# A change to a kernel

A Trainium2 kernel in raw Bass. Each change is traced through the code before it is run; then its result is given, and at the end why.

## The inputs

From the reference program:

~~~python
D_MODEL = 1024
BATCH = 1
SEQ = 256
DEPTH = 2
CHUNK = 64
Q_BLOCK = 128
MEM_LEN = 256
ROPE_THETA = 10000.0
NORM_EPS = 1e-6
D_FF = 2816
DIFF_HEADS = 4
DIFF_HEAD_DIM = 64
DIFF_V_DIM = 2 * DIFF_HEAD_DIM
SB_HEADS = 8
SB_HEAD_DIM = 64
A_QK_WIDTH = 2 * DIFF_HEADS * DIFF_HEAD_DIM
A_V_WIDTH = DIFF_HEADS * DIFF_V_DIM
B_WIDTH = SB_HEADS * SB_HEAD_DIM
AB_SPLITS = (A_QK_WIDTH, 2 * A_QK_WIDTH, 2 * A_QK_WIDTH + A_V_WIDTH,
             2 * A_QK_WIDTH + A_V_WIDTH + B_WIDTH, 2 * A_QK_WIDTH + A_V_WIDTH + 2 * B_WIDTH)
AB_IN_WIDTH = 2 * A_QK_WIDTH + A_V_WIDTH + 3 * B_WIDTH
AB_MIX_WIDTH = A_V_WIDTH + B_WIDTH
MLA_HEADS = 16
MLA_Q_RANK = 512
MLA_KV_RANK = 256
MLA_NOPE_DIM = 64
MLA_ROPE_DIM = 32
MLA_V_DIM = 64
MLA_QK_DIM = MLA_NOPE_DIM + MLA_ROPE_DIM
XM_HEADS = 4
XM_HEAD_DIM = 128
XM_WIDTH = XM_HEADS * XM_HEAD_DIM
N_EVEN = (DEPTH + 1) // 2
N_ODD = DEPTH // 2
HEAD_DIM = 64
GLA_HEADS = 4
GLA_WIDTH = GLA_HEADS * HEAD_DIM
GLA_GATE_RANK = 16
def setup_inputs(seed=0):
    out = dict(first_inputs(seed))
    for name, value in second_inputs(seed + 1).items():
        if name != "x":
            out[name + "_2"] = value
    return out
def setup_inputs(seed=0):
    import zlib
    import numpy as np
    out = dict(_drawn_inputs(seed))
    spreads = {}
    factors = {'ffn_norm': 3.277,
     'diff_q_norm': 4.822,
     'diff_k_norm': 4.705,
     'diff_subln': 4.989,
     'mla_q_norm': 8.0,
     'mla_kv_norm': 8.0,
     'mla_qk_norm_q': 8.0,
     'mla_qk_norm_k': 8.0,
     'xm_norm': 8.0,
     'xm_mem_norm': 8.0,
     'xm_q_norm': 8.0,
     'xm_k_norm': 8.0,
     'gla_b_a_2': 7.236,
     'gla_ln_w_2': 7.008,
     'gla_ln_b_2': 45.19,
     'rwkv_mu_vres_2': 4.369,
     'rwkv_w2_2': 8.0,
     'rwkv_a0_2': 8.0,
     'rwkv_v0_2': 8.0,
     'rwkv_k_k_2': 51.597,
     'rwkv_k_a_2': 5.782,
     'rwkv_ln_w_2': 8.0,
     'rwkv_ln_b_2': 46.97,
     'nsa_pos_k_2': 64.0,
     'nsa_pos_v_2': 61.286,
     'nsa_wk1_2': 5.961,
     'nsa_wk2_2': 5.705}
    for name, (base, spread) in spreads.items():
        noise = np.random.default_rng([zlib.crc32(name.encode()), seed]).standard_normal(out[name].shape)
        drawn = base * np.exp(spread * noise) if base else spread * noise
        out[name] = jnp.asarray(drawn.astype(out[name].dtype))
    for name, factor in factors.items():
        out[name] = (out[name] * factor).astype(out[name].dtype)
    return out
~~~

## The kernel

This version passes the check below. Parts that the changes do not touch are left out, as marked.

~~~python
import math
from contextlib import ExitStack
import numpy as np
import concourse.bass as bass
from concourse import mybir
F32 = mybir.dt.float32
I32 = mybir.dt.int32
F32R = mybir.dt.float32r
ALU = mybir.AluOpType
ACT = mybir.ActivationFunctionType
AX = mybir.AxisListType.X
MUL, ADD, SUB, MIN, MAX = ALU.mult, ALU.add, ALU.subtract, ALU.min, ALU.max
SHR = ALU.logical_shift_right
D = 1024
# ... lines 15 to 98 left out
    def up(self, engine, kind, key):
        name = kind + "_" + engine
        n = self.count[name] = self.count.get(name, 0) + 1
        if self.counting:
            assert (kind, key) not in self.value, (kind, key)
            self.value[kind, key] = (name, n)
        assert self.value[kind, key] == (name, n), (kind, key)
        return self.sem(name), 1
    def at(self, kind, key):
        if self.counting:
            return None, 0
        name, n = self.value[kind, key]
        return self.sem(name), n
class Counted:
    def then_inc(self, sem, n):
        return self
COUNTED = Counted()
class Engine:
    def __init__(self, K, name, e):
        self.K, self.name, self.e = K, name, e
# ... lines 119 to 121 left out
    def wait_ge(self, sem, n):
        if self.e is not None and self.covered.get(id(sem), 0) < n:
            self.e.wait_ge(sem, n)
            self.covered[id(sem)] = n
    def knows(self, sem, n):
        return self.e is not None and self.covered.get(id(sem), 0) >= n
    def up(self, kind, key):
        return self.K.S.up(self.name, kind, key)
    def then(self, ins, kind=None, key=None):
        if kind is None:
            self.n_own += 1
            sem, n = self.K.S.sem(self.own), self.n_own
            ins.then_inc(sem, 1)
        else:
            ins.then_inc(*self.up(kind, key))
            sem, n = self.K.S.at(kind, key)
        self.wait_ge(sem, n)
# ... lines 139 to 146 left out
    def act(self, out, x, func, **k):
        if self.e is None:
            return COUNTED
        if func in (ACT.Exp, ACT.Ln):
            self.exp_ln_table()
        elif func == ACT.Sigmoid:
            self.exp_ln = False
        return self.e.activation(out, x, func, **k)
# ... lines 155 to 162 left out
    def ts(self, out, a, s1, s2, op0, op1=None):
        if self.e is None:
            return COUNTED
        if op1 is None:
            return self.e.tensor_scalar(out, a, s1, None, op0)
        return self.e.tensor_scalar(out, a, s1, s2, op0, op1)
# ... lines 169 to 178 left out
    def cp(self, out, a):
        if self.e is None:
            return COUNTED
        if self.name == "act":
            return self.e.activation(out, a, ACT.Copy)
        return self.e.tensor_copy(out, a)
    def scaled(self, out, a, s):
        if self.name == "act":
            return self.act(out, a, ACT.Copy, scale=s)
        return self.ts(out, a, s, None, MUL)
# ... lines 189 to 218 left out
class Kern:
    def __init__(self, nc, ctx):
        self.nc, self.ctx, self.S = nc, ctx, Signals(nc, ctx)
# ... lines 222 to 224 left out
        self.x = make("x", 2 * D)[:, :].rearrange("p (k t) -> p k t", k=8)
        self.rows = make("rows", 768)
        self.squares, self.square, self.R = (self.rows[:, 256 * i:256 * i + 256] for i in range(3))
# ... lines 228 to 258 left out
    def at(self, kind, key):
        return self.S.at(kind, key)
# ... lines 261 to 302 left out
    def psum(self, key):
        return self.ps[self.where[key]]
# ... lines 305 to 310 left out
    def gain(self, stage):
        if stage[0] == "f":
            l, h = FFN_STAGES.index(stage) // 2, FFN_STAGES.index(stage) % 2
            return self.col(("ffn", stage), lambda I: I["ffn_norm"][l, h], D, "fix")
        l, n = int(stage[1]), "mix_norm" if stage[0] == "m" else "xm_norm"
        return self.col((n, l), lambda I: I[n][l], D, "one")
def bc(ap, n, at=1):
# ... lines 318 to 324 left out
    before = K.pairs[u.pair - NU] if u.pair >= NU else None
    old = K.units[u.n - RING] if u.n >= RING else None
    return (before is None or before.piece <= e.piece) and (old is None or old.pair is not None or old.piece <= e.piece)
def act_split(e, K):
# ... lines 329 to 332 left out
    e.act(u.his, u.src, ACT.Copy).then_inc(*e.up("split_hi", u.n))
# ... lines 334 to 354 left out
def rstd(e, K, out, ss, n, eps=EPS, scale=1.0, kind=()):
# ... lines 356 to 360 left out
    e.then(e.ts(a, ss, 1.0 / n, eps, MUL, ADD), *kind)
    e.then(e.ts(t.bitcast(I32), a.bitcast(I32), 1, None, SHR))
    e.then(e.ts(out.bitcast(I32), t.bitcast(I32), -1, 0x5F3759DF, MUL, ADD))
# ... lines 364 to 371 left out
def act_rms(e, K, name, src, tmp, ss, need):
# ... lines 373 to 376 left out
    e.act(tmp[:, 0, :], src[:, 0, :], ACT.Copy, scale=ss[:, 0:1]).then_inc(*e.up("normed", (name, 0)))
def dve_rms(e, K, name, src, tmp, ss, n, need):
# ... lines 379 to 383 left out
    e.ts(tmp[:, 1, :], src[:, 1, :], ss[:, 1:2], None, MUL).then_inc(*e.up("normed", (name, 1)))
def pe_turn(e, K, ring, name, src, g, need, g0=0):
# ... lines 386 to 393 left out
def evict_turn(e, K, name, dst, g, gain=None):
# ... lines 395 to 403 left out
def act_turn_split(e, K, name, x, g, gain=None):
    b3 = K.psum((name, g))[:, :].rearrange("p (k t) -> p k t", k=2)
    e.wait_ge(*K.at("turned", (name, g)))
    if gain is None:
        ins = e.act(x[0][:, 2 * g:2 * g + 2, :], b3, ACT.Copy)
    else:
        e.act(x[0][:, 2 * g, :], b3[:, 0, :], ACT.Copy, scale=gain[:, 2 * g:2 * g + 1])
        ins = e.act(x[0][:, 2 * g + 1, :], b3[:, 1, :], ACT.Copy, scale=gain[:, 2 * g + 1:2 * g + 2])
    ins.then_inc(*e.up("split_x", (name, g)))
def dve_turn_split(e, K, name, x, g, gain=None):
# ... lines 414 to 422 left out
def turn_split(e, K, name, x, g, gain=None):
    (act_turn_split if e.name == "act" else dve_turn_split)(e, K, name, x, g, gain)
def pe_lin(e, K, ring, name, x, w, k0, k1, kc, c0, m, need):
# ... lines 426 to 430 left out
    for k in range(k0, k1):
# ... lines 432 to 437 left out
        for tb in range(2):
            ts, o = slice(128 * tb, 128 * tb + 128), bk[tb][:, 0:m]
            e.mm(o, x[0][:, k, ts], u.hi(i), k == 0, False)
            e.mm(o, x[0][:, k, ts], u.lo(i), False, False)
            ins = e.mm(o, x[1][:, k, ts], u.hi(i), False, k == kc - 1)
# ... lines 443 to 447 left out
def evict_lin(e, K, name, dst, c, m, r=None):
# ... lines 449 to 495 left out
def evict_cols(e, K, name, dst, n=2, R=None):
    e.wait_ge(*K.at("summed", name))
    b = K.psum(name)[:, 0:256 * n].rearrange("p (k t) -> p k t", k=n)
    (e.cp(dst, b) if R is None else e.tt(dst, b, bc(R, n), MUL)).then_inc(*e.up("evicted", name))
# ... lines 500 to 503 left out
def pe_out(e, K, s, x, w, g, k0, k1, kc, need, parts=range(2)):
# ... lines 505 to 527 left out
def out_sum(K, s, j, n=1):
# ... lines 529 to 551 left out
def dve_x(e, K, s, j, add=None):
# ... lines 553 to 564 left out
        e.wait_ge(*K.x_at(s, j))
        x = K.x[:, j, :]
        if j == 0:
            e.then(e.tt(K.squares, x, x, MUL))
        else:
            e.then(e.tt(K.square, x, x, MUL), *(("squares", n) if j == 7 else ()))
            if j < 7:
                e.then(e.tt(K.squares, K.squares, K.square, ADD))
def x_need(K, s):
    return lambda k: [K.at("split_x", (s, k))]
def pe_column_sums(e, K, ring, name, sums):
    b = K.bank(e, ring, name)
    for n, xs in enumerate(sums):
        for tb in range(2):
            for i, x in enumerate(xs):
                ins = e.mm(b[:, 2 * n + tb:2 * n + tb + 1], x[:, 128 * tb:128 * tb + 128], K.onec, i == 0, i == len(xs) - 1,
                           free=True)
    ins.then_inc(*e.up("summed", name))
def pe_rows(e, K, ring, name, c, need):
    b = K.bank(e, ring, name)
    e.wait_ge(*need)
    for tb in range(2):
        ins = e.mm(b[:, 128 * tb:128 * tb + 128], c[:, tb:tb + 1].broadcast_to([128, 128]), K.ident, True, True)
    ins.then_inc(*e.up("summed", name))
def pe_rs(e, K, ring, s, i):
    if i == 0:
        e.wait_ge(*K.at("squares", s))
        pe_column_sums(e, K, ring, (s, "ss"), [[K.squares, K.square]])
    else:
        pe_rows(e, K, ring, (s, "R"), K.r, K.at("rstd", s))
def act_rs(e, K, s, i):
    if i:
        e.wait_ge(*K.at("summed", (s, "R")))
        e.cp(K.R, K.psum((s, "R"))[:, 0:256]).then_inc(*e.up("evicted", (s, "R")))
def dve_rs(e, K, s, i):
    if i == 0:
        e.wait_ge(*K.at("summed", (s, "ss")))
        rstd(e, K, K.r, K.psum((s, "ss"))[:, 0:2], D, kind=("evicted", (s, "ss"))).then_inc(*e.up("rstd", s))
def ln_area(K):
    a = [K.area(18432 + 256 * i, 256) for i in range(4)]
    return a + [K.area(19456, 2048, k=8, t=256)]
def ln_columns(K, s):
    n, l = ("ln1" if s[0] == "b" else "ln2"), (0 if s in ("b0", "f4") else 1)
    return [K.col((n + a, l), lambda I, a=a: I[n + "_" + a + "_2"][l], D, "fix") for a in "wb"]
def ln_eps(K):
    return K.const("ln_eps", lambda I: np.full((128, 1), 1e-5, np.float32), 1, "fix")
def centred(K, s, i):
    return K.at(*(("evicted", (s, "C")) if i == 7 else ("ln_centred", (s, i))))
def pe_ln(e, K, ring, s, what, i):
    half, dev, sq, M, squares = ln_area(K)
    if what == "lc":
        b = K.bank(e, ring, (s, "C"))
        e.wait_ge(*K.at("ln_half", s))
        e.mm(b[:, 0:256], K.onec.broadcast_to([128, 128]), half, True, True).then_inc(*e.up("summed", (s, "C")))
    elif what == "ls":
        b = [K.bank(e, OUT if s[0] == "b" else ring, (s, "lmean")), K.bank(e, ring, (s, "ls"))]
        first = ln_added(s)
        sums = [(0, dev)] if s[0] == "f" else [(0, 4), (0, 5)]
        sums += [(1, sq)] + [(n, k) for k in range(4, 8) for n in range(2) if k > first and (n or k > 5 or s[0] == "f")]
        end = [max(i for i, x in enumerate(sums) if x[0] == n) for n in range(2)]
        for i, (n, k) in enumerate(sums):
            start = i == min(m for m, x in enumerate(sums) if x[0] == n)
            if k is dev or k is sq:
                e.wait_ge(*K.at("ln_added", s))
            else:
                e.wait_ge(*(K.at("ln_squares", (s, k)) if n else centred(K, s, k)))
                k = squares[:, k, :] if n else K.x[:, k, :]
            ins = e.mm(b[n][:, 0:256], K.onec.broadcast_to([128, 128]), k, start, i == end[n])
            if i == end[n]:
                ins.then_inc(*e.up("summed", (s, ("lmean", "ls")[n])))
def ln_added(s):
    return 6 if s[0] == "f" else 3
def vector_norm(s, i):
    return AFTER[s] != "out" and i % 2 == 0
def act_ln(e, K, s, what, i):
    half, dev, sq, M, squares = ln_area(K)
    if what == "ld":
        e.exp_ln_table()
        e.wait_ge(*centred(K, s, i))
        e.act(squares[:, i, :], K.x[:, i, :], ACT.Square).then_inc(*e.up("ln_squares", (s, i)))
    elif what == "ls":
# ... lines 646 to 652 stand in the diff
        x = K.x[:, i, :]
        if vector_norm(s, i):
            e.wait_ge(*K.at("normed", (s, i)))
            e.cp(K.h_hi[:, i, :], x).then_inc(*e.up("split_hi", (AFTER[s], i)))
        else:
            e.wait_ge(*K.at("ln_scaled", (s, i)))
            if AFTER[s] != "out":
                e.act(K.h_hi[:, i, :], x, ACT.Identity, scale=w, bias=b).then_inc(*e.up("split_hi", (AFTER[s], i)))
            e.act(x, x, ACT.Identity, scale=w, bias=b).then_inc(*e.up("normed", (s, i)))
def dve_ln(e, K, s, what, i):
    half, dev, sq, M, squares = ln_area(K)
    x = K.x
    if what == "ld":
        e.wait_ge(*K.at("summed", (s, "C")))
        e.wait_ge(*K.at("evicted", (s, "x", last_of(s, i))))
# ... lines 668 to 677 stand in the diff
    elif what == "lx":
        if i < 8:
            e.wait_ge(*K.at("ln_rstd", s))
            e.wait_ge(*K.at("ln_shifted", (s, i)))
            e.tt(x[:, i, :], x[:, i, :], K.R, MUL).then_inc(*e.up("ln_scaled", (s, i)))
            if i + SHIFTED < 8:
                dve_shift(e, K, s, i + SHIFTED)
            if vector_norm(s, i):
                w, b = (c[:, i:i + 1] for c in ln_columns(K, s))
                e.wait_ge(*K.at("ln_scaled", (s, i)))
                e.ts(x[:, i, :], x[:, i, :], w, b, MUL, ADD).then_inc(*e.up("normed", (s, i)))
        if i and AFTER[s] != "out":
            k = i - 1
            e.wait_ge(*K.at("split_hi", (AFTER[s], k)))
            e.wait_ge(*K.at("normed", (s, k)))
# ... lines 693 to 699 stand in the diff
    half, dev, sq, M, squares = ln_area(K)
    x = K.x
    if what == "x" and 0 < i < 4:
        for k in (0, 1) if i == 1 else (i,):
            e.wait_ge(*K.at("evicted", (s, "x", last_of(s, k))))
        e.then(e.tt(half, x[:, 0, :] if i == 1 else half, x[:, i, :], ADD), *(("ln_half", s) if i == 3 else ()))
    elif what == "ld" and 0 < i <= ln_added(s):
        for k in (0, 1) if i == 1 else (i,):
            e.wait_ge(*centred(K, s, k))
            e.wait_ge(*K.at("ln_squares", (s, k)))
        if s[0] == "f":
            e.tt(dev, x[:, 0, :] if i == 1 else dev, x[:, i, :], ADD)
        e.then(e.tt(sq, squares[:, 0, :] if i == 1 else sq, squares[:, i, :], ADD), *(("ln_added", s) if i == ln_added(s) else ()))
def ln_pieces(s, out):
    p, d = [], [("ld", i) for i in range(8)]
    for j in range(8):
        p += out[j] if s[0] == "f" or j != 5 else []
        p += [("x", j)]
        if j == 4:
            p += [("lc", 0)] + (out[5] if s[0] == "b" else []) + d[0:5]
        elif j > 4:
            p += [d[j]]
    warm = [("warm", 0)] * (12 if s == "f4" else 0)
    return p + [("ls", 0)] + warm + [("lm", 0)] + [("lx", i) for i in range(9)]
LN = ("lc", "ld", "ls", "lm", "lx")
DOWN = ((0, 8), (8, 16), (16, 22))
class Ffn:
    kind = "ffn"
    def __init__(self, K, stage):
        self.stage, self.i = stage, FFN_STAGES.index(stage)
        i = self.i
        self.second = i >= 4
        self.work = [[K.f_work[:, 1024 * a + 256 * j:1024 * a + 256 * j + 256] for a in range(3)] for j in range(4)]
        self.half = [K.f_work[:, 256 * j:256 * j + 256] for j in range(2)]
        if self.second:
            l = i - 4
            self.wg, self.wu, self.wd = (lambda I, n=n: I["ffn_w_%s_2" % n][l] for n in ("gate", "up", "down"))
        else:
            l, h = i // 2, i % 2
            self.wg, self.wu, self.wd = (lambda I, n=n: I["ffn_w_" + n][l, h] for n in ("gate", "up", "down"))
    def order(self, engine):
        hi, lo = [("split_hi", 0)] * 2, [("split_lo", 0)] * 2
        out = [] if self.stage != "f0" else ([("warm", 0)] * 9 + x_order(range(2)) + hi + x_order((2,)) + lo + x_order(range(3, 6))
                                             + hi + x_order((6,)) + lo + x_order((7, 8)))
        p = lambda *pieces: list(pieces)
        gate = lambda j, h, *then: [("gate", (j, h))] + list(then)
        if self.second:
            for j in range(3):
                out += self.steady(j)
        else:
            out += gate(0, 0) + gate(0, 1, ("rs", 0)) + gate(1, 0, ("sum", (0, 0))) + gate(1, 1, ("sum", (0, 1)))
            out += gate(2, 0, ("sum", (1, 0)), ("rs", 1), ("scale", 0))
            out += gate(2, 1, ("root", 0), ("sum", (1, 1)), ("scale", 1), ("prod", 0))
            out += gate(3, 0, ("hi", 0), ("root", 1), ("sum", (2, 0)), ("scale", 2), ("prod", 1))
            out += gate(3, 1, ("hi", 1), ("root", 2), ("sum", (2, 1)), ("sum", (3, 0)), ("scale", 3), ("prod", 2))
            out += gate(4, 0, ("hi", 2), ("root", 3), ("sum", (3, 1)), ("prod", 3), ("sum", (4, 0)), ("scale", 4))
            out += gate(4, 1, ("hi", 3), ("root", 4), ("sum", (4, 1)), ("prod", 4))
        for j in range(3 if self.second else 5, 22):
            out += self.steady(j)
            if self.stage == "f0" and j in (6, 10):
                out += p(("mem", int(j == 10)))
        out += p(("hi", 21))
        down = [[("down", (j, n)) for n in range(3)] for j in range(8)]
        down[0:2] = [down[0][0:2] + down[1][0:2] + down[0][2:], down[1][2:]]
        if self.second:
            return out + ln_pieces(self.stage, down)
        return out + sum((down[j] + [("add", j)] for j in range(8)), []) + [("add", 8)]
    def steady(self, j):
        return ([("gate", (j, 0))] + ([("hi", j - 1)] if j else []) + [("sum", (j, 0)), ("scale", j),
                ("gate", (j, 1)), ("root", j), ("sum", (j, 1)), ("prod", j)])
def pe_ffn(e, K, F, what, i):
    s = F.stage
    if what == "gate":
        j, side = i
        if F.second and j < 2:
            if i == (0, 0):
                pe_first_gates(e, K, F)
            return
        halves = [side] if j else [0, 1] if side == 0 else []
        per = 4 if (s, j) == ("f0", 0) else 8
# ... lines 780 to 841 left out
def act_ffn(e, K, F, what, i):
# ... lines 843 to 862 left out
    elif what == "hi":
        e.wait_ge(*K.at("product", (s, i)))
        e.act(K.f_hi[:, i, :], F.work[i % 4][2], ACT.Copy).then_inc(*e.up("split_f", (s, i)))
# ... lines 866 to 888 left out
def dve_ffn(e, K, F, what, i):
# ... lines 890 to 899 left out
    elif what == "scale" and not F.second:
        g = F.work[i % 4][0]
        e.wait_ge(*K.at("evicted", (s, i, 0)))
        e.wait_ge(*K.at("evicted", (s, "R")))
        e.tt(g, g, K.R, MUL).then_inc(*e.up("scaled", (s, i)))
# ... lines 905 to 913 left out
    elif what == "add":
        def add():
            o, t, x = dve_half(e, K, F, i)
            e.then(e.stt(t, o, 0.5, K.R, MUL, MUL))
# ... lines 918 to 973 left out
def act_attn(e, K, A, u, step):
    st = A.stats[u]
    if step == 0:
        e.wait_ge(*K.at("maxima", (A.name, u)))
        src = K.psum((A.name, u, "s"))
        for q in range(2):
            c = slice(256 * q, 256 * q + 256)
            ins = e.act(A.s(u)[:, c], src[:, c], ACT.Exp, bias=st[:, q:q + 1], accum_out=st[:, 2 + q:3 + q],
# ... lines 982 to 989 left out
def dve_attn(e, K, A, u, step):
# ... lines 991 to 996 left out
    elif step == 1:
        e.wait_ge(*K.at("evicted", (A.name, u, "s")))
        e.then(e.rec(st[:, 4:6], st[:, 2:4]))
        for q in range(2):
            x = A.s(u)[:, 256 * q:256 * q + 256]
            ins = e.ts(x, x, st[:, 4 + q:5 + q], None, MUL)
# ... lines 1003 to 1014 left out
    def __init__(self, K, name, q, k, v, mask, bufs, stats, lanes, ready, free, gate=None, factor=None):
# ... lines 1016 to 1066 left out
def act_pairs(e, K, A, j, step):
    a = A.before(j)
    if step == 0:
        for p in range(2):
# ... lines 1071 to 1077 left out
            e.act(A.s(j, p)[:, 0:256], src[:, 0:256], ACT.Exp, bias=m[:, 1:2], scale=f[1], accum_out=n[:, 1:2])
            e.act(A.s(j, p)[:, 256:384], src[:, 256:384], ACT.Exp, bias=m[:, 0:1], scale=f[0], accum_out=n[:, 0:1]).then_inc(
# ... lines 1080 to 1086 left out
def dve_pairs(e, K, A, j, step):
# ... lines 1088 to 1100 left out
    elif step == 1:
# ... lines 1102 to 1108 left out
        for p in range(2):
            x = A.s(j, p)
            e.ts(x[:, 0:256], x[:, 0:256], r[:, 2 * p + 1:2 * p + 2], None, MUL)
            e.ts(x[:, 256:384], x[:, 256:384], r[:, 2 * p:2 * p + 1], None, MUL).then_inc(*e.up("scaled", (A.name, j, p)))
# ... lines 1113 to 1123 left out
    assert all(next(it, None) is None for it in its.values()), (stage, engine)
    return out
def merge(*lists):
    at = sorted(((n + 0.5) / len(xs), k, n) for k, xs in enumerate(lists) for n in range(len(xs)))
# ... lines 1128 to 1132 left out
def dve_head_norm(e, K, name, x, sq, ss, gain, d, scale, need, kind="normed"):
# ... lines 1134 to 1137 left out
    e.then(rstd(e, K, ss, ss, d, scale=scale))
# ... lines 1139 to 1147 left out
    return (K.const((n, d), lambda I, i=i: rope_table(d, i), 2 * d, area).rearrange("p (t d) -> p t d", t=2)
            for i, n in enumerate(("cos", "sin")))
# ... lines 1150 to 1165 left out
def dve_mem(e, K, i):
    if i:
        e.wait_ge(*K.at("summed", ("mem", "ss")))
        rstd(e, K, K.rm, K.psum(("mem", "ss"))[:, 0:2], D, kind=("evicted", ("mem", "ss"))).then_inc(*e.up("rstd", "mem"))
def pool_mem(e, K, i):
    if i == 0:
        M = Memory(K)
        e.wait_ge(K.S.sem("loaded_m"), 16)
        e.then(e.tt(M.squares, M.T[:, 0, :], M.T[:, 0, :], MUL))
        for k in range(1, 8):
            e.then(e.tt(M.square, M.T[:, k, :], M.T[:, k, :], MUL))
            e.then(e.tt(M.squares, M.squares, M.square, ADD), *(("squares", "mem") if k == 7 else ()))
class CrossKv:
    def __init__(self, K, l):
# ... lines 1180 to 1187 left out
        self.mgain = K.col(("xmm", l), lambda I: I["xm_mem_norm"][l], D, "one")
# ... lines 1189 to 1200 left out
def act_ck(e, K, V, i):
    if i == 0:
# ... lines 1203 to 1205 left out
        for k in range(8):
            e.act(K.m[0][:, k, :], V.mem[:, k, :], ACT.Copy, scale=V.mgain[:, k:k + 1]).then_inc(*e.up("split_mh", (V.name, k)))
# ... lines 1208 to 1234 left out
        self.K, self.stage, self.l = K, stage, int(stage[1])
# ... lines 1236 to 1278 left out
        K.released[u.n] = ("summed", (s, "q", 3))
# ... lines 1280 to 1299 left out
def act_cross(e, K, T, what, i):
# ... lines 1301 to 1306 left out
    elif what == "nq":
        e.wait_ge(*K.at("evicted", (s, "ms")))
        e.then(e.act(T.ms, T.ms, ACT.Ln, scale=1.0 / 128, bias=T.eps))
        e.act(T.ms, T.ms, ACT.Exp, scale=-0.5).then_inc(*e.up("rsqrt", s))
# ... lines 1311 to 1453 left out
def act_diff(e, K, T, h, step):
    n = h % 2
    if step == 0:
        for p in range(2):
# ... lines 1458 to 1462 left out
            e.act(x[:, 0:256], src[:, 0:256], ACT.Exp, bias=m[:, 1:2], scale=f[:, 1:2], accum_out=sums[:, 1:2])
            e.act(x[:, 256:384], src[:, 256:384], ACT.Exp, bias=m[:, 0:1], scale=f[:, 0:1], accum_out=sums[:, 0:1]).then_inc(
# ... lines 1465 to 1475 left out
    elif step == 3:
# ... lines 1477 to 1479 left out
        e.then(e.act(T.f[n], K.psum(("diff", h, "ss"))[:, 0:256], ACT.Ln, scale=-1.0 / 128, bias=T.eps), "evicted",
               ("diff", h, "ss"))
        e.act(T.f[n], T.f[n], ACT.Exp, scale=-0.5, bias=T.share).then_inc(*e.up("rsqrt", ("diff", h)))
# ... lines 1483 to 1486 left out
def dve_diff(e, K, T, h, step):
# ... lines 1488 to 1498 left out
    elif step == 1:
# ... lines 1500 to 1504 left out
        e.then(e.ts(r[:, 2:4], r[:, 2:4], T.lam[:, 0:1], None, MUL))
        e.ts(a[:, 0:256], a[:, 0:256], r[:, 1:2], None, MUL)
        e.then(e.ts(a[:, 256:384], a[:, 256:384], r[:, 0:1], None, MUL))
# ... lines 1508 to 1583 left out
def act_stick(e, K, T, m, step):
    a = T.logs[m % 2]
    for p in range(2 if step < 2 else 0):
        z = K.psum(("stick", m, "z", p))[:, 0:384]
        if step == 0:
# ... lines 1589 to 1593 left out
            e.act(a[p], a[p], ACT.Ln, bias=K.onec).then_inc(*e.up("logs", ("stick", m, p)))
# ... lines 1595 to 1601 left out
def dve_mixer0(e, K, T, what, i):
# ... lines 1603 to 1615 left out
    elif what in ("qb", "kb"):
        e.wait_ge(*K.at("evicted", (T.stage, "R")))
        if what == "qb":
            e.wait_ge(*K.at("summed", (T.stage, what, i)))
            b = K.psum((T.stage, what, i))[:, :].rearrange("p (k t) -> p k t", k=2)
            e.stt(T.qbT[:, 2 * i:2 * i + 2, :], b, 64 ** -0.5, bc(K.R, 2), MUL,
                  MUL).then_inc(*e.up("evicted", (T.stage, what, i)))
        else:
            evict_cols(e, K, (T.stage, what, i), T.kbT[:, 2 * i:2 * i + 2, :], R=K.R)
# ... lines 1625 to 1650 left out
        e.then(rstd(e, K, T.qs, T.qs, 1, scale=64 ** -0.5))
        e.then(e.tt(f, f, K.r.unsqueeze(2).broadcast_to([128, 2, 8]), MUL), "factor", T.stage)
    elif what == "lam":
# ... lines 1654 to 1658 left out
        e.ts(T.lam[:, 0:1], T.lam[:, 0:1], -LAM0, None, ADD).then_inc(*e.up("lambda", "lam"))
# ... lines 1660 to 1702 left out
        self.both = K.st[0:96, 52:53]
# ... lines 1704 to 1764 left out
def act_rsqrt(e, K, key, x, eps):
    e.wait_ge(*K.at("evicted", key))
    e.then(e.act(x, x, ACT.Ln, bias=eps))
    e.act(x, x, ACT.Exp, scale=-0.5).then_inc(*e.up("rsqrt", key))
# ... lines 1769 to 1949 left out
def act_head_ln(e, K, name, step, sq, rs, eps):
# ... lines 1951 to 1954 left out
    else:
        e.wait_ge(*K.at("variance", name))
        e.then(e.act(rs, two("variance"), ACT.Ln, scale=1.0 / 64, bias=eps), "evicted", (name, "variance"))
        e.act(rs, rs, ACT.Exp, scale=-0.5).then_inc(*e.up("rstd", name))
# ... lines 1959 to 1961 left out
class DeltaBlock:
    def __init__(self, K, at, G):
        m3 = lambda i: K.area(at + 512 * i, 512, j=4, t=128)
        self.M = {n: m3(i) for i, n in enumerate(("N8", "A8", "Ao16", "Ao32", "Rb", "Rk", "Ak"))}
        self.P1 = m3(7)
        self.N2 = self.A4 = self.Zt = self.M["N8"]
        self.A2 = self.Td = self.M["A8"]
# ... lines 1969 to 1971 left out
class Block2:
    kind = "block"
    def __init__(self, K, stage):
# ... lines 1975 to 1983 left out
        self.R, self.A, self.B, self.K_, self.YT = (two(4096 + 512 * i) for i in range(5))
# ... lines 1985 to 2039 left out
        self.S = K.area(G + 7840, 240, t=2, h=8, c=15)
# ... lines 2041 to 2108 left out
R_PRODUCTS = (("B", "A", ("N8",)), ("A", "B", ("A8", "Ao16", "Ao32")), ("K_", "A", ("Ak",)), ("B", "R", ("Rb",)),
              ("K_", "R", ("Rk",)))
# ... lines 2111 to 2120 left out
def r_products(T):
    return {"A": T.A, "B": T.B, "K_": T.K_, "R": T.R}
# ... lines 2123 to 2217 left out
def pe_delta(e, K, T, what, i, xT):
    s, l, V = T.stage, T.l, T.block_of(what, i)
    M = V.M
# ... lines 2221 to 2236 left out
        K.released[u.n] = ("summed", (s, "aa"))
# ... lines 2238 to 2244 left out
        K.released[u.n] = ("summed", (s, "v2"))
# ... lines 2246 to 2256 left out
        K.released[u.n] = ("summed", (s, "g2"))
# ... lines 2258 to 2265 left out
    elif what == "rm":
# ... lines 2267 to 2269 left out
        ts = slice(128 * tb, 128 * tb + 128)
        for p in range(2):
# ... lines 2272 to 2275 left out
            for j in range(2):
                ins = e.mm(b[:, 128 * j:128 * j + 128], x[rows, j, ts], y[rows, j, ts], True, True)
            ins.then_inc(*e.up("summed", (s, "rm", tb, n, p)))
    elif what == "ri":
        tb, n = i
        key = lambda m: (s, "ri", tb, m)
        if n == 0:
            for m, x, y in ((1, "N8", "A8"), (2, "A8", "N8")):
                b = K.bank(e, RB, key(m))
                e.wait_ge(*K.at("evicted", (s, "rm", tb, 1, 1)))
                each(e, b, M[x], M[y]).then_inc(*e.up("summed", key(m)))
# ... lines 2287 to 2299 left out
        elif n in (3, 5):
# ... lines 2301 to 2303 left out
            each(e, b, M[o], V.P1).then_inc(*e.up("summed", key((n, "r6"))))
# ... lines 2305 to 2313 left out
    elif what == "ru":
        tb, n = i
        b = K.bank(e, RB, (s, "ru", tb, n))
        if n == 0:
# ... lines 2318 to 2321 left out
            for h in range(4):
                c = head_cols(h)
                e.mm(b[:, c], V.P1[:, h, :], T.Atm[:, tb, c], True, True)
                ins = e.mm(b[:, 256 + c.start:256 + c.stop], M["Ak"][:, h, :], T.Vtm[:, tb, c], True, True)
# ... lines 2326 to 2331 left out
    elif what == "rG":
# ... lines 2333 to 2335 left out
        for h in (0, 2, 1, 3):
            p, j, c = h // 2, h % 2, head_cols(h)
            ins = e.mm(b[64 * p:64 * p + 64, 128 * j:128 * j + 128], V.TA[:, c], M["Rb"][:, h, :], True, True)
# ... lines 2339 to 2368 left out
    elif what == "rY":
# ... lines 2370 to 2375 left out
        for x, y in ((V.AV, M["Rb"]), (T.Vtm[:, tb, :], M["Rk"])):
# ... lines 2377 to 2383 left out
def by_chunk(e, T, out, x):
    for c in range(4):
        ins = e.act(out[:, c, :], x, ACT.Copy, scale=T.c32[:, c:c + 1])
    return ins
def act_delta(e, K, T, what, i):
# ... lines 2389 to 2400 left out
    elif what == "rw2":
        for n, x, c in (("lw", T.lw, T.w0), ("aa", T.aa, T.a0)):
            e.wait_ge(*K.at("summed", (s, n)))
            for j in range(2):
                ins = e.act(x[:, j, :], K.psum((s, n))[:, 256 * j:256 * j + 256], ACT.Sigmoid, bias=c[:, j:j + 1])
            ins.then_inc(*e.up("evicted", (s, n)))
    elif what == "rv" and l:
        e.wait_ge(*K.at("summed", (s, "v2")))
        for j in range(2):
            ins = e.act(T.A[:, j, :], K.psum((s, "v2"))[:, 256 * j:256 * j + 256], ACT.Sigmoid, bias=T.v0[:, j:j + 1])
# ... lines 2411 to 2414 left out
    elif what == "rkk" and i == 1:
        e.wait_ge(*K.at("evicted", (s, "rkk")))
        e.then(e.act(T.Kt, T.Bt, ACT.Ln, scale=2.0 ** 20))
        e.act(T.Kt, T.Kt, ACT.Exp, scale=-0.5, bias=T.c20).then_inc(*e.up("rsqrt", s))
    elif what == "rbon" and i:
        e.wait_ge(*K.at("evicted", (s, "rbon")))
        for j in range(2):
            ins = e.act(T.bonus[:, j, :], T.rrs[:, j, :], ACT.Identity, bias=T.rln[1][:, j:j + 1])
        ins.then_inc(*e.up("bonus", s))
    elif what == "rdec":
        L, X, c = T.YT, T.lw, -math.exp(-0.5)
        e.wait_ge(*K.at("scanned", s))
        e.act(T.K_, L, ACT.Exp, scale=-c).then_inc(*e.up("exps", (s, "K_")))
        e.wait_ge(*K.at("scanned", (s, "before")))
        e.act(T.A, X, ACT.Exp, scale=c).then_inc(*e.up("exps", (s, "A")))
        e.act(T.R, L, ACT.Exp, scale=c).then_inc(*e.up("exps", (s, "r")))
        e.wait_ge(*K.at("scanned", (s, "after")))
        e.act(T.Bt, T.Bt, ACT.Exp, scale=c).then_inc(*e.up("exps", (s, "after")))
# ... lines 2433 to 2476 left out
def dve_delta(e, K, T, what, i):
    s, l, V = T.stage, T.l, T.block_of(what, i)
    M = V.M
# ... lines 2480 to 2489 left out
    elif what == "rmix":
        th = MX[0:64, 6, :]
        e.wait_ge(*K.at("sigmoid", (s, "th")))
        e.ts(th, th, 2.0, -1.0, MUL, ADD).then_inc(*e.up("tanh", s))
# ... lines 2494 to 2499 left out
    elif what == "rkk":
        name = (s, "rkk")
        if i == 0:
            e.wait_ge(*K.at("mixed", (s, 1)))
            for j in range(2):
                ins = e.ts(T.kn[:, j, :], T.k[:, j, :], T.kkc[:, j:j + 1], None, MUL)
            e.then(ins)
            e.then(e.tt(T.Bt, T.kn, T.kn, MUL), "squares", name)
        elif i == 1:
            e.wait_ge(*K.at("summed", name))
            e.then(e.ts(T.Bt, K.psum(name)[:, :].rearrange("p (k t) -> p k t", k=2), 1e-24, None, MAX), "evicted", name)
# ... lines 2511 to 2516 left out
    elif what == "rkp":
        e.wait_ge(*K.at("normed", (s, "rkk")))
        e.wait_ge(*K.at("evicted", (s, "aa")))
        for j in range(2):
            ins = e.ts(T.kp[:, j, :], T.aa[:, j, :], 1.0, T.kac[:, j:j + 1], SUB, MUL)
        e.then(ins)
        e.then(e.stt(T.kp, T.kp, 1.0, T.k, ADD, MUL), "normed", (s, "kp"))
    elif what == "rbon" and i == 0:
# ... lines 2525 to 2529 left out
        for j in range(2):
            ins = e.ts(T.rsq[:, j, :], T.rsq[:, j, :], T.rkc[:, j:j + 1], None, MUL)
# ... lines 2532 to 2536 left out
    elif what == "rdec":
# ... lines 2538 to 2553 left out
        e.tt(T.R, T.R, T.r, MUL).then_inc(*e.up("decayed", (s, "R")))
# ... lines 2555 to 2561 left out
    elif what == "rm":
# ... lines 2563 to 2569 left out
        for p in range(2):
# ... lines 2571 to 2573 left out
            for o in R_PRODUCTS[n][2]:
                ins = e.tt(M[o][:, 2 * p:2 * p + 2, :], b, bc(T.msk[o], 2), MUL)
# ... lines 2576 to 2579 left out
        if n == 0:
            e.tt(V.P1, M["N8"], bc(K.ident, 4), ADD).then_inc(*e.up("begun", (s, tb)))
# ... lines 2582 to 2598 left out
    elif what == "rG":
        name = (s, "rG", i)
        e.wait_ge(*K.at("summed", name))
        e.tt(V.G, T.R[:, :, 128 * i:128 * i + 128], K.psum(name)[:, 0:256].rearrange("p (k t) -> p k t", k=2),
# ... lines 2603 to 2644 left out
def pe_gla(e, K, T, what, i, xT):
# ... lines 2646 to 2658 left out
        K.released[u.n] = ("summed", (s, "ga"))
# ... lines 2660 to 2674 left out
    elif what == "ge" and i[1] == 1:
# ... lines 2676 to 2678 left out
        for m in range(4):
            tb, j = m // 2, m % 2
            ts = slice(128 * tb, 128 * tb + 128)
            for p in range(2):
                r = half_rows(p)
                ins = e.mm(b[p][:, 128 * m:128 * m + 128], T.XK[n % 2][r, j, ts], T.XQ[n % 2][r, j, ts], True, True)
# ... lines 2685 to 2704 left out
def act_gla(e, K, T, what, i):
    s = T.stage
    if what == "gp":
        if i == 0:
            e.wait_ge(*K.at("summed", (s, "gp", 0)))
            e.act(T.gq, K.psum((s, "gp", 0))[:, :].rearrange("p (k t) -> p k t", k=2), ACT.Copy,
# ... lines 2711 to 2715 left out
    elif what == "ga" and i == 0:
# ... lines 2717 to 2719 left out
        e.then(e.act(t, t, ACT.Exp, scale=-1.0))
        e.act(t, t, ACT.Ln, bias=K.onec).then_inc(*e.up("logs", (s, "g")))
# ... lines 2722 to 2746 left out
def dve_gla(e, K, T, what, i):
    s = T.stage
    y, B, t = T.gy, T.gB, T.gE[0]
    if (what, i) == ("ga", 0):
        e.wait_ge(*K.at("summed", (s, "ga")))
        for j in range(2):
            ins = e.ts(y[:, j, :], K.psum((s, "ga"))[:, 256 * j:256 * j + 256], T.ba[:, j:j + 1], None, ADD)
        e.then(ins, "evicted", (s, "ga"))
    elif (what, i) == ("ga", 1):
        e.wait_ge(*K.at("absolute", s))
        e.then(e.ts(y, y, 0.0, 1.0 / 16, MIN, MUL))
    elif what == "ga":
# ... lines 2759 to 2761 left out
        for j in range(2):
            for tb in range(2):
                ts = slice(128 * tb, 128 * tb + 128)
                ins = e.scan(B[:, j, ts], ones, y[:, j, ts], 0.0, MUL, ADD)
# ... lines 2766 to 2792 left out
    elif what == "gO":
# ... lines 2794 to 2801 left out
        else:
# ... lines 2803 to 2806 left out
            for j in range(2):
                ins = e.ts(y[:, j, :], y[:, j, :], T.gln[0][:, j:j + 1], T.gln[1][:, j:j + 1], MUL, ADD)
# ... lines 2809 to 2950 left out
def dve_nsa(e, K, T, what, i):
# ... lines 2952 to 2955 left out
    elif what == "nq":
        for t in range(2):
            e.wait_ge(*K.at("evicted", ((s, "np", 0), t)))
        e.then(e.ts(T.q, T.q, 0.125, None, MUL))
# ... lines 2960 to 3005 left out
    elif what == "nd":
# ... lines 3007 to 3017 left out
        e.then(e.ts(T.hu, T.hu, 0.044715, 1.0, MUL, ADD))
# ... lines 3019 to 3039 left out
DVE = {"ffn": dve_ffn, "mixer0": dve_mixer0, "cross": dve_cross, "mla": dve_mla, "block": dve_block}
# ... lines 3041 to 3095 left out
    before = {0: (0,), 2: (1, 2), 4: (3,)}
# ... lines 3097 to 3117 left out
    K = Kern(nc, ctx)
    K.begin(True)
    K.CD = {a: K.Cs[:, 0:1] for a in K.ncol}
    for name, program in (("pe", pe_program), ("act", act_program), ("dve", dve_program), ("pool", pool_program)):
        program(Engine(K, name, None), K)
    K.W = nc.dram_tensor("in_w", [len(K.units), 128, UNIT], F32, kind="ExternalInput").ap()
    K.CD = {a: nc.dram_tensor("in_c" + a, [128, n], F32, kind="ExternalInput").ap()[:, :] for a, n in K.ncol.items()}
    K.XD = nc.dram_tensor("in_x", [128, 8, 256], F32, kind="ExternalInput").ap()
    K.MD = nc.dram_tensor("in_m", [128, 8, 256], F32, kind="ExternalInput").ap()
    K.OUT = nc.dram_tensor("out_0_dram", [128, 8, 256], F32, kind="ExternalOutput").ap()
# ... lines 3128 to 3147 left out
def kernel(**inputs):
# ... lines 3149 to 3153 left out
        K = build(nc, ctx)
    I = {k: _np.asarray(v) for k, v in inputs.items()}
# ... lines 3156 to 3167 left out
    return _np.ascontiguousarray(r.results[0]["out_0_dram"].reshape(128, 8, 256).transpose(2, 1, 0)).reshape(1, 256, D)
~~~

## The check

Each version is built for the chip and then run in the instruction-level simulator with its race detector on. The run must end, and the outputs must be finite and agree with the reference within bounds. A version can fail by a data race, a semaphore race, a deadlock, NaN or inf, wrong values, a read of memory that it has not written, or a refusal by the build. The simulator fills memory that was never written with NaN and refuses most reads of bytes that still belong to an earlier tile.

## Change 1, to the kernel above

~~~diff
--- before.py
+++ after.py
@@ -646,7 +646,8 @@
         e.wait_ge(*K.at("summed", (s, "lmean")))
         e.act(K.R, K.psum((s, "lmean"))[:, 0:256], ACT.Square, scale=1.0 / D).then_inc(*e.up("ln_mean_squares", s))
         e.wait_ge(*K.at("evicted", (s, "ls")))
-        e.then(e.act(K.R, K.R, ACT.Ln, bias=ln_eps(K)))
+        e.wait_ge(*K.at("ln_mean", s))
+        e.then(e.act(K.R, K.R, ACT.Ln, bias=ln_eps(K)), "evicted", (s, "lmean"))
         e.act(K.R, K.R, ACT.Exp, scale=-0.5).then_inc(*e.up("ln_rstd", s))
     elif what == "lx" and i < 8:
         w, b = (c[:, i:i + 1] for c in ln_columns(K, s))
@@ -668,10 +669,11 @@
         ins = e.stt(x[:, i, :], K.psum((s, "C"))[:, 0:256], -1.0 / 512, x[:, i, :], MUL, ADD)
         ins.then_inc(*(e.up("evicted", (s, "C")) if i == 7 else e.up("ln_centred", (s, i))))
     elif what == "ls":
+        e.wait_ge(*K.at("summed", (s, "lmean")))
+        e.ts(M, K.psum((s, "lmean"))[:, 0:256], 1.0 / D, None, MUL).then_inc(*e.up("ln_mean", s))
         e.wait_ge(*K.at("ln_mean_squares", s))
         e.wait_ge(*K.at("summed", (s, "ls")))
         e.stt(K.R, K.psum((s, "ls"))[:, 0:256], 1.0 / D, K.R, MUL, SUB).then_inc(*e.up("evicted", (s, "ls")))
-        e.ts(M, K.psum((s, "lmean"))[:, 0:256], 1.0 / D, None, MUL).then_inc(*e.up("evicted", (s, "lmean")))
     elif what == "lm":
         for k in range(SHIFTED):
             dve_shift(e, K, s, k)
@@ -693,7 +695,7 @@
             e.tt(K.h_lo[:, k, :], x[:, k, :], K.h_hi.bitcast(F32)[:, k, :], SUB).then_inc(*e.up("split_x", (AFTER[s], k)))
 SHIFTED = 2
 def dve_shift(e, K, s, k):
-    e.wait_ge(*K.at("evicted", (s, "lmean")))
+    e.wait_ge(*K.at("ln_mean", s))
     x, M = K.x[:, k, :], ln_area(K)[3]
     e.tt(x, x, M, SUB).then_inc(*e.up("ln_shifted", (s, k)))
 def pool_ln(e, K, s, what, i):
~~~

### Trace

1. The diff, hunk by hunk.
- Hunk 1 (`act_ln`, "ls"): ScalarE gains a wait on ("ln_mean", s). The Ln on `K.R` now increments ("evicted", (s, "lmean")) instead of the engine's own semaphore.
- Hunk 2 (`dve_ln`, "ls"): the `ts` that reads PSUM (s, "lmean") and writes `M` moves to the head of the piece, behind a wait on ("summed", (s, "lmean")). It increments the new key ("ln_mean", s).
- Hunk 3 (`dve_shift`): it waits on ("ln_mean", s) instead of ("evicted", (s, "lmean")).
- Touched: PSUM bank (s, "lmean"), columns 0:256; `M`, `K.R`; semaphores ln_mean_dve, evicted_act, evicted_dve and ScalarE's own semaphore.

2. Are the counters consistent? `up` names a semaphore `kind + "_" + engine` and records (name, n) per key in the counting pass. The key ("evicted", (s, "lmean")) is still raised once per stage, now on evicted_act. Every `at` looks the key up, so the shifted counts on evicted_act and evicted_dve follow on their own. ("ln_mean", s) is raised once per stage: 1 in the first layer-norm stage, 2 in the next, and so on. The asserts in `up` hold. One semaphore is added, and `sem()` is not printed.

3. Is the ScalarE read-after-write still guarded? `e.then(ins, "evicted", (s, "lmean"))` increments the key and then runs `self.wait_ge(sem, n)` on it. The Exp therefore still starts after the Ln completes.

4. Is there a cycle of waits? ScalarE runs: wait summed lmean, Square, wait evicted ls, wait ln_mean, Ln. VectorE runs: wait summed lmean, `ts`, wait ln_mean_squares, wait summed ls, `stt`. The `ts` depends only on TensorE and the Square depends only on TensorE. The `stt` depends on the Square and the Ln depends on both VectorE instructions. TensorE takes both banks before it raises either "summed", and a later reuse of the lmean bank waits for the Ln, which needs nothing from later TensorE work. The graph is acyclic.

5. Who writes `M` before `dve_shift` reads it? The `ts` writes it, and `e.wait_ge(*K.at("ln_mean", s))` precedes `e.tt(x, x, M, SUB)` for k = 0, 1 in "lm" and for k = 2 to 7 in "lx". The operands of the `ts` are unchanged and legal: one PSUM input on VectorE and an SBUF output.

6. Does the shift overwrite `x` while TensorE still reads it? The matmuls that read `K.x[:, k, :]` are the n = 0 entries of `sums`, and ("summed", (s, "lmean")) rides on `end[0]`. VectorE waits on that key directly. For an "f" stage `sums` is (0,dev), (1,sq), (0,7), (1,7), so `end` is [2, 3]. ScalarE's Square reads of `x` ("ld") lie behind ("summed", (s, "ls")) and ln_added, and VectorE passes that wait before "lm". The pool's reads of `x` in "f" stages precede its ln_added instruction, which TensorE waits on. Those orders are as before.

7. Is the bank released too early? The release now comes from the Ln, which follows the wait on ln_mean (the VectorE read is complete) and the wait on evicted ls. The `stt` behind evicted ls waited on ln_mean_squares, so the ScalarE read is complete too. Both readers finish before the release.

8. Do the two readers of the lmean bank overlap? ScalarE:
`e.wait_ge(*K.at("summed", (s, "lmean")))`, then `e.act(K.R, K.psum((s, "lmean"))[:, 0:256], ACT.Square, ...)`.
VectorE after the change:
`e.wait_ge(*K.at("summed", (s, "lmean")))`, then `e.ts(M, K.psum((s, "lmean"))[:, 0:256], ...)`.
Before the change the `ts` stood behind `e.wait_ge(*K.at("ln_mean_squares", s))`, so it started only after the Square had completed. That wait now comes after the `ts`. On ScalarE the wait on ln_mean comes after the Square. Both instructions are released by the same increment of summed_pe, and both cover all 128 partitions and columns 0:256 of one bank. No line orders one before the other.

9. Does a read against a read count? The Trainium skill, "PSUM — Partial Sum Buffer", states that two engines on one bank and quadrant at once raise `PSUM_COLLISION`, with a ScalarE read against a VectorE read included, and that colliding readers mostly get wrong data. The missing order is structural. It is present in every layer-norm stage, beginning with the first one that reaches "ls".

10. Weighing. The counters, waits, `M`, `x` and the bank release all close (steps 2 to 7). The one fault found is the unordered pair of step 8, which exists on every schedule. The values that are read would be right in a simulator that does not corrupt colliding reads, so the outcome depends on the detector treating two readers of one bank as a conflict. The check lists a PSUM bank conflict among its races, so the forecast is a data race at the first "ls" piece.

Verdict before the run: it fails with a data race (chance of passing: 17 in 100).

### Result

The version failed with a data race.

~~~text
PsumBankConflict: PSUM bank conflict (core 0): Activation READ(ps2) and the earlier DVE READ(ps2) both use PSUM bank 2, partitions 0-31, and nothing orders them: the earlier instruction is DVE instruction #1848 and engine Activation is only synchronized with DVE instructions through #1845.
Prior Instruction I-21521 : DVE TensorScalarPtr wait:S[summed_pe]>=231 out=[dt.float32@scratch_set+19200:[[31768, 128], [1, 256]]] in=[dt.float32@ps2_set:[[512, 128], [1, 256]], 0.0009765625] op0=AluOpType.mult reverse0=False op1=AluOpType.bypass reverse1=False apply_transpose=False is_tensor_scalar_addr=False is_scalar_tensor_tensor=False is_tensor_tensor_scan=False negate_second_output=False  update:S[ln_mean_dve]++1
Current Instruction I-15715 : ACT Activation wait:S[summed_pe]>=231 out=[dt.float32@rows_set+512:[[768, 128], [1, 256]]] in=[dt.float32@ps2_set:[[512, 128], [1, 256]], 0, 0.0009765625, 0] func=ActivationFunctionType.Square  update:S[ln_mean_squares_act]++1
~~~

## Trying a fix

Step 8 found it: DVE `TensorScalarPtr` (#1848, raising `ln_mean_dve`) and the ACT `Square` both wait on `summed_pe` at 231, and ACT knows DVE only through #1845. Waiting on `ln_mean` before the Square orders these reads of bank 2 and keeps the early `M`.

~~~diff
--- before.py
+++ after.py
@@ -645,7 +645,7 @@
     elif what == "ls":
         e.wait_ge(*K.at("summed", (s, "lmean")))
+        e.wait_ge(*K.at("ln_mean", s))
         e.act(K.R, K.psum((s, "lmean"))[:, 0:256], ACT.Square, scale=1.0 / D).then_inc(*e.up("ln_mean_squares", s))
         e.wait_ge(*K.at("evicted", (s, "ls")))
-        e.wait_ge(*K.at("ln_mean", s))
         e.then(e.act(K.R, K.R, ACT.Ln, bias=ln_eps(K)), "evicted", (s, "lmean"))
         e.act(K.R, K.R, ACT.Exp, scale=-0.5).then_inc(*e.up("ln_rstd", s))
~~~

The Square now starts after the VectorE `ts` completes. That `ts` waits only for TensorE, so no cycle forms, and the Ln still releases the bank after both reads. No increment or count changes. The remaining risk is the earlier write of `M`, no longer behind `ln_mean_squares` and the sum of `ls`: a left-out user of that area could collide. TensorE's order before the mean sum likely covers such users. Chance of passing: 90 in 100.

The patched version passed the check.

The run confirms that a wait on `ln_mean` before the Square orders the two readers; the patched version was not run on a chip. The patch cures the fault and keeps the early `M` and the release by the Ln. It gives up any overlap of the `ts` with the Square. The forecast's view that TensorE's order likely covers other users of `M`'s area was a guess at left-out lines; the run met no conflict there.

## Why change 1 failed

In the original kernel the `ts` stood behind the ln_mean_squares wait, so it began after the Square had completed.

The rule comes from the Trainium skill, "PSUM — Partial Sum Buffer", and the check applies it: two engines may not use one bank and quadrant at once, two reads included. On a chip, by that page, overlapping reads end the run with status 1004 and mostly return wrong data (not run on a chip).

The trace in hindsight. Step 8 decided it, and step 9 supplied the rule. One sentence of step 10 is false: the check as printed names a data race and a semaphore race, and it does not list a PSUM bank conflict. The result settles the doubt of step 10: the detector treats two readers of one bank on different engines as a conflict. Steps 2 and 4 leaned on left-out lines (`sem()`, `K.bank`); the patched version built and passed with both. The message does not name the stage, so "the first "ls" piece" is likely but not confirmed.

To carry over. When a PSUM access is moved across a wait, list every other engine's access to the same bank and quadrant, reads included, and find the wait that orders each pair. Two engines waiting on the same TensorE semaphore value are not ordered with each other by those waits alone.
